# A change to a kernel

A Trainium2 kernel in raw Bass. Each change is traced through the code before it is run; then its result is given, and at the end why.

## The inputs

From the reference program:

~~~python
D_MODEL = 1024
BATCH = 1
SEQ = 256
DEPTH = 1
CONV_WIDTH = 512
CONV_K = 3
N_HEADS = 8
HEAD_DIM = 64
V_DIM = 2 * HEAD_DIM
ATTN_QK = N_HEADS * 2 * HEAD_DIM
ATTN_V = N_HEADS * V_DIM
Q_BLOCK = 128
N_BUCKETS = 32
MAX_DISTANCE = 128
N_EXPERTS = 32
TOP_K = 4
D_EXPERT = D_MODEL
SWIGLU_ALPHA = 1.702
SWIGLU_LIMIT = 7.0
MOE_BLOCK = 256
D_IN = 3 * CONV_WIDTH + 2 * ATTN_QK + ATTN_V + 2 * D_MODEL
EPS = 1e-6
kernel_name = "hybrid_conv_diffattn_moe_adaln_block"
_drawn_inputs = setup_inputs
def setup_inputs(seed: int = 0) -> dict:
    key = jax.random.key(seed)
    ks = jax.random.split(key, 32)
    f32 = jnp.float32
    L = DEPTH
    def nrm(k, shape, scale):
        return jax.random.normal(k, shape, f32) * scale
    return {
        'x': nrm(ks[0], (BATCH, SEQ, D_MODEL), 1.0),
        'c': nrm(ks[1], (BATCH, D_MODEL), 1.0),
        'w_ada': nrm(ks[2], (L, D_MODEL, 6 * D_MODEL), 0.5 * D_MODEL ** -0.5),
        'b_ada': nrm(ks[3], (L, 6 * D_MODEL), 0.02),
        'norm1_g': 1.0 + nrm(ks[4], (L, D_MODEL), 0.02),
        'norm2_g': 1.0 + nrm(ks[5], (L, D_MODEL), 0.02),
        'w_in': nrm(ks[6], (L, D_MODEL, D_IN), D_MODEL ** -0.5),
        'conv_w': nrm(ks[7], (L, CONV_K, CONV_WIDTH), CONV_K ** -0.5),
        'conv_b': nrm(ks[8], (L, CONV_WIDTH), 0.02),
        'w_out_conv': nrm(ks[9], (L, CONV_WIDTH, D_MODEL), CONV_WIDTH ** -0.5),
        'lambda_q1': nrm(ks[10], (L, HEAD_DIM), 0.1),
        'lambda_k1': nrm(ks[11], (L, HEAD_DIM), 0.1),
        'lambda_q2': nrm(ks[12], (L, HEAD_DIM), 0.1),
        'lambda_k2': nrm(ks[13], (L, HEAD_DIM), 0.1),
        'subln_g': 1.0 + nrm(ks[14], (L, V_DIM), 0.02),
        'w_o_attn': nrm(ks[15], (L, ATTN_V, D_MODEL), ATTN_V ** -0.5),
        'w_merge': nrm(ks[16], (L, D_MODEL, D_MODEL), D_MODEL ** -0.5),
        'w_router': nrm(ks[17], (L, D_MODEL, N_EXPERTS), D_MODEL ** -0.5),
        'b_router': nrm(ks[18], (L, N_EXPERTS), 0.01),
        'w_gate_up': nrm(ks[19], (L, N_EXPERTS, D_MODEL, 2 * D_EXPERT), D_MODEL ** -0.5),
        'b_gate_up': nrm(ks[20], (L, N_EXPERTS, 2 * D_EXPERT), 0.02),
        'w_down': nrm(ks[21], (L, N_EXPERTS, D_EXPERT, D_MODEL), D_EXPERT ** -0.5),
        'b_down': nrm(ks[22], (L, N_EXPERTS, D_MODEL), 0.02),
        'rel_bias_table': nrm(ks[23], (N_BUCKETS, N_HEADS), 0.5),
        'normf_g': 1.0 + nrm(ks[24], (D_MODEL,), 0.02),
    }
def setup_inputs(seed=0):
    import zlib
    import numpy as np
    out = dict(_drawn_inputs(seed))
    spreads = {}
    factors = {'norm1_g': 4.313,
     'norm2_g': 27.712,
     'conv_b': 57.152,
     'lambda_q1': 200.0,
     'lambda_q2': 200.0,
     'subln_g': 179.748,
     'b_router': 56.64,
     'b_gate_up': 64.0,
     'b_down': 200.0,
     'normf_g': 24.77,
     'lambda_k2': 6.813,
     'rel_bias_table': 7.046}
    for name, (base, spread) in spreads.items():
        noise = np.random.default_rng([zlib.crc32(name.encode()), seed]).standard_normal(out[name].shape)
        drawn = base * np.exp(spread * noise) if base else spread * noise
        out[name] = __import__('jax').numpy.asarray(drawn.astype(out[name].dtype))
    for name, factor in factors.items():
        out[name] = (out[name] * factor).astype(out[name].dtype)
    return out
~~~

## The kernel

This version passes the check below. Parts that the changes do not touch are left out, as marked.

~~~python
import math
from contextlib import ExitStack
import numpy as np
import concourse.bass as bass
from concourse import mybir
F32 = mybir.dt.float32
F32R = mybir.dt.float32r
I32 = mybir.dt.int32
ALU = mybir.AluOpType
ACT = mybir.ActivationFunctionType
AX = mybir.AxisListType.X
P = 128
D = 1024
S = 256
KD = D // P
T = S // P
CONV = 512
KC = CONV // P
H = 8
HD = 64
VD = 2 * HD
NB = 32
MAX_DISTANCE = 128
E = 32
# ... lines 25 to 30 left out
LAM_INIT = 0.8 - 0.6 * math.exp(-0.3 * 0)
MASKED = -3.0e38
TAKEN = 3.0e38
SLOT = 2048
# ... lines 35 to 40 left out
V_G1, V_G2, V_CB, V_CW, V_SUB, V_C = 0, 8, 16, 20, 32, 33
NVEC = 41
M_SH1, M_SC1, M_SH2, M_SC2 = 0, 8, 24, 32
C_ID, C_TRI, C_ONE, C_IOTA, C_THR, C_PAIR, C_FLIP = 0, 128, 256, 384, 448, 452, 454
# ... lines 45 to 47 left out
PANEL_COL = {CB: 0, CC: 512, CU: 1024, Q0: 1536, Q1: 2048, K0: 2560, K1: 3072, V0: 3584, V1: 4096,
# ... lines 49 to 80 left out
class Steps:
# ... lines 82 to 85 left out
    def done(self, ins):
        self.n += 1
        return ins.then_inc(self.sem, 1)
    def wait(self):
        self.eng.wait_ge(self.sem, self.value())
def dap(ap, offset, dims):
    return bass.AP(tensor=ap.tensor, offset=ap.offset + offset, ap=dims)
def block_kernel(nc, x, c, w_ada, b_ada, norm1_g, norm2_g, w_in, conv_w, conv_b, w_out_conv,
# ... lines 94 to 96 left out
    with ExitStack() as ctx:
# ... lines 98 to 108 left out
        x_sb = sb("x_sb", T * D)[:, :].rearrange("p (t n) -> p t n", t=T)
# ... lines 110 to 133 left out
        w_hi = [at(f"w_hi{n}", o_w[2 * n], SLOT, F32R)[:, :].rearrange("p (k n) -> p k n", k=4) for n in range(2)]
        w_lo = [at(f"w_lo{n}", o_w[2 * n + 1], SLOT, F32R)[:, :].rearrange("p (k n) -> p k n", k=4) for n in range(2)]
        x_hi = at("x_hi", o_hh, 2048, F32R)[:, :].rearrange("p (k n) -> p k n", k=KD)
        x_lo = at("x_lo", o_hl, 2048, F32R)[:, :].rearrange("p (k n) -> p k n", k=KD)
# ... lines 138 to 148 left out
        xn = r_xn[:, :].rearrange("p (t n) -> p t n", t=T)
# ... lines 150 to 158 left out
        hankel = r_gb[:, :].rearrange("p (h n) -> p h n", h=H)
# ... lines 160 to 163 left out
        bada = r_bada[:, :].rearrange("p (b n) -> p b n", b=4)
# ... lines 165 to 169 left out
        hot = r_conv[0:NB, 128:512]
        g_sb = r_conv[0:H, 512:896]
        rows = r_conv[0:NVEC, 896:1024]
        cs32 = r_cu[:, 1288:1544].rearrange("p (k n) -> p k n", k=KD)
        lam_rows = r_conv[0:1, 1280:1536].rearrange("p (a n) -> p a n", a=4)
        table = r_conv[0:NB, 1536:1544]
        lam_s = r_conv[0:1, 1544:1552]
        csig = r_conv[:, 1552:1560]
# ... lines 178 to 192 left out
        ident = cst[:, C_ID:C_ID + 128]
        tri = cst[:, C_TRI:C_TRI + 128]
        ones = cst[:, C_ONE:C_ONE + 128]
# ... lines 196 to 203 left out
        vecT = piece(NVEC)
# ... lines 205 to 207 left out
        wr = piece(KD * E).rearrange("p (k n) -> p k n", k=KD)
        wra = piece(KD * E).rearrange("p (k n) -> p k n", k=KD)
        wsh = piece(E)
        brb = piece(E)
        stat = piece(8)
# ... lines 213 to 216 left out
        nlam = piece(1)
# ... lines 218 to 236 left out
        ps = ctx.enter_context(nc.psum_tensor("ps", [P, 8, 512], F32))
        scratch = nc.dram_tensor("bias_rows", (H, 384), F32, kind="Internal").ap()
        first_landed = [sem(f"first{n}_landed") for n in range(KD)]
        stage_landed = [sem(f"stage{n}_landed") for n in range(WIDE)]
        slot_landed = [sem(f"slot{n}_landed") for n in range(NSLOT + TWICE)]
        ada_used, up_used, down_used = sem("ada_used"), sem("up_used"), sem("down_used")
        x_landed, rows_landed, ada_b_landed = sem("x_landed"), sem("rows_landed"), sem("ada_b_landed")
        ada_rest_landed = sem("ada_rest_landed")
        bada_cleared = sem("bada_cleared")
        bias_in, bias_out, bias_back = sem("bias_in"), sem("bias_out"), sem("bias_back")
        wr_landed, late_landed, nf_landed = sem("wr_landed"), sem("late_landed"), sem("nf_landed")
        vec_turned, vec_ready = sem("vec_turned"), sem("vec_ready")
        c_ready, lam_landed, lam_exp, lam_ready, lam_out = (sem("c_ready"), sem("lam_landed"), sem("lam_exp"),
                                                          sem("lam_ready"), sem("lam_out"))
        csig_ready = sem("csig_ready")
        g_made, g_ready, flip_done, flip_read, bias_whole = (sem("g_made"), sem("g_ready"), sem("flip_done"),
                                                             sem("flip_read"), sem("bias_whole"))
        sumsq, xn_ready, x_turned = sem("sumsq"), sem("xn_ready"), sem("x_turned")
        xT_act, xT_dve = sem("xT_act"), sem("xT_dve")
        mod_ready, mod_turned, modT_ready = sem("mod_ready"), sem("mod_turned"), sem("modT_ready")
        gate_rows, gates_ready, a1_ready = sem("gate_rows"), sem("gates_ready"), sem("a1_ready")
        half_done, hi_ready, lo_ready = sem("half_done"), sem("hi_ready"), sem("lo_ready")
        h_hi_ready, h_lo_ready, conv_hi, conv_lo = sem("h_hi_ready"), sem("h_lo_ready"), sem("conv_hi"), sem("conv_lo")
# ... lines 260 to 287 left out
        r_x_ready, r_o_ready, r_x1_ready, r_fin_ready = (
            sem("r_x_ready"), sem("r_o_ready"), sem("r_x1_ready"), sem("r_fin_ready"))
# ... lines 290 to 299 left out
        def wait_front_used(eng, what):
            if what[0] == "ada":
                eng.wait_ge(ada_used, KD * what[1] + what[2] + 1)
            else:
                eng.wait_ge(lo_ready, what[1] + 1)
        def wait_product(eng, p, h):
            eng.wait_ge(half_done, 2 * LAST_CHUNK[p] + h + 1)
# ... lines 307 to 313 left out
        def front_source(what):
# ... lines 315 to 318 left out
            if p in PANEL_COL:
                w, col = win, PANEL_COL[p]
            else:
                w = {OC0: w_out_conv, OC1: w_out_conv, WO0: w_o_attn, WO1: w_o_attn, MG0: w_merge, MG1: w_merge}[p]
                w, col = w[0].rearrange("(k p) n -> p k n", p=P), 512 * (p in (OC1, WO1, MG1))
# ... lines 324 to 326 left out
        def _(sp):
# ... lines 328 to 335 left out
            for t in range(T):
                sp.dma_start(x_sb[:, t, :], x_dram[t]).then_inc(x_landed, 16)
            sp.dma_start(cst[:, :], consts[:, 0:C_FLIP]).then_inc(rows_landed, 16)
            def ada_half(half):
                for c in range(4):
                    n = 4 * half + c
                    if n >= 5:
                        sp.wait_ge(ada_used, n - 4)
# ... lines 344 to 348 left out
                    if n == 0:
                        for i, v in enumerate((lambda_q1, lambda_k1, lambda_q2, lambda_k2)):
                            sp.dma_start(lam_rows[:, i, :], v).then_inc(lam_landed, 16)
                        sp.dma_start(table, rel_bias_table).then_inc(bias_in, 16)
                        sp.dma_start(hot, buckets).then_inc(bias_in, 16)
                        sp.dma_start(flip, consts[:, C_FLIP:C_FLIP + 128]).then_inc(bias_in, 16)
                    if n == 1:
                        sp.wait_ge(bada_cleared, 1)
                        for g in range(2):
                            sp.dma_start(bada[32 * g:32 * g + 32, 0:2, :],
                                         dap(b_ada, 1024 * g, [[0, 32], [512, 2], [1, 512]])).then_inc(ada_b_landed, 16)
            ada_half(0)
            for n, what in enumerate(STREAM):
# ... lines 362 to 369 left out
                if early == 0:
                    sp.wait_ge(x_turned, 1)
                elif early == 1:
                    sp.wait_ge(h_hi_ready, 2)
                    sp.wait_ge(h_lo_ready, 2)
                elif early == 2:
                    sp.wait_ge(scores_read, H)
# ... lines 377 to 384 left out
            for j in range(len(EARLY), NSLOT + TWICE):
# ... lines 386 to 389 left out
                elif j < 9 + STAGE:
                    sp.wait_ge(lo_ready, STAGE_LAST[j - 9] + 1)
                elif j < 11 + STAGE:
                    sp.wait_ge(half_done, 2 * (len(CHUNKS) - 1))
# ... lines 394 to 424 left out
        def _(pool):
            own = Steps(pool, pool_step)
            def root(dst, src, n, t=0):
                w = slice(t, t + src.shape[1])
                own.done(nc.gpsimd.tensor_scalar(padded[:, w], src, 1.0 / n, EPS, ALU.mult, ALU.add))
                own.wait()
                return nc.gpsimd.tensor_tensor(dst, padded[:, w], minus_half[:, w], ALU.pow)
            def root_of_halves(t):
                own.done(nc.gpsimd.tensor_tensor(stat[:, 4 + t:5 + t], stat[:, 4 + t:5 + t], stat[:, 6 + t:7 + t],
                                                 ALU.add))
                own.wait()
                return root(stat[:, 2 + t:3 + t], stat[:, 4 + t:5 + t], D, t)
            nc.gpsimd.memset(r_bada[:, 0:1024], 0.0).then_inc(bada_cleared, 1)
            own.done(nc.gpsimd.memset(minus_half, -0.5))
            pool.wait_ge(sumsq, 2)
            root(stat[:, 2:4], stat[:, 0:2], D).then_inc(r_x_ready, 1)
            pool.wait_ge(flip_read, 4)
            nc.gpsimd.affine_select(out=bias_t, in_=bias_t, compare_op=ALU.is_ge, fill=MASKED, base=P,
                                    pattern=[[0, H], [-1, S]], channel_multiplier=1).then_inc(bias_whole, 1)
            for h in range(H):
# ... lines 445 to 448 left out
            pool.wait_ge(scores_done, H)
            pool.wait_ge(o_turned, H)
            nc.gpsimd.memset(bgu, 0.0).then_inc(kv_dead, 1)
            pool.wait_ge(pT_ready, H)
            pool.wait_ge(o_ready, H)
# ... lines 454 to 459 left out
            for t in range(T):
                nc.gpsimd.tensor_copy(acc[:, t, :], x_sb[:, t, :]).then_inc(acc_started, 1)
            for t in range(T):
                pool.wait_ge(fin_sumsq, 2 * t + 2)
                root_of_halves(t).then_inc(r_fin_ready, 1)
        @block.tensor
# ... lines 466 to 482 stand in the diff
                wait_chunk(pe, ("ada", b, k))
                buf = front_chunk(STREAM.index(("ada", b, k)))[0]
                for g in range(4):
                    m = pe.matmul(ps[32 * g:32 * g + 32, 6, :], cs32[:, k, :], buf[:, 512 * g:512 * g + 512],
                                  start=(k == 0), stop=(k == KD - 1))
                m.then_inc(ada_used, 1)
# ... lines 489 to 495 stand in the diff
                for r in range(4):
                    m = pe.matmul(ps[32 * r:32 * r + 32, 6, :], cs32[:, 2 * c + r // 2, :],
                                  ada_first[4 * half + c][:, 512 * r:512 * r + 512], start=(c == 0), stop=(c == 3))
                m.then_inc(ada_used, 1)
            def mod_turn(b):
                for j in range(4):
                    row = mod[b][:, j * P:j * P + P]
                    if b < 2:
                        m = pe.matmul(ps[:, 7, 2 * j:2 * j + 2], row, pair_sum, start=True, stop=True)
# ... lines 505 to 515 stand in the diff
                    hi, lo = x_hi, x_lo
                    pe.wait_ge(h_lo_ready, 1 if n < 3 else 2)
                elif p in (OC0, OC1):
                    hi, lo = b_hi, b_lo
                    pe.wait_ge(conv_lo, 1)
                elif p in (WO0, WO1):
                    hi, lo = o_hi, o_lo
                    pe.wait_ge(oT_ready, H)
                else:
                    hi, lo = x_hi, x_lo
                    pe.wait_ge(m_lo, 2 * j + 2)
                pe.wait_ge(lo_ready, n + 1)
                wh, wl = w_hi[n % 2], w_lo[n % 2]
                ends = n == LAST_CHUNK[p]
                for h in range(2):
                    bank = panel_bank(p, h)
                    if n in (1, 2):
                        pe.wait_ge(xT_act, 2)
                        pe.wait_ge(xT_dve, 2)
                    elif j == 0 and p > Q0:
                        wait_evacuated(pe, Q0 if p == Q1 else p - 1, h)
# ... lines 537 to 542 stand in the diff
                        parts = [(ps[:, bank, :], x_part[:, 4 * j + k, toks], w_part[:, k, :])
                                 for k in range(4) for x_part, w_part in ((hi, wh), (hi, wl), (lo, wh))]
                        groups = [parts]
                    else:
                        groups = []
                        for blk in range(2):
                            col = (2 * h + blk) * P
                            groups.append([(ps[:, bank, blk * S:blk * S + S], w_part[:, k, col:col + P],
                                            x_part[:, 4 * j + k, :])
                                           for k in range(4) for w_part, x_part in ((wh, hi), (wh, lo), (wl, hi))])
                    for group in groups:
                        for i, (out_ap, lhs, rhs) in enumerate(group):
                            first = group is groups[0] and j == 0 and i == 0
                            last = group is groups[-1] and ends and i == len(group) - 1
                            m = pe.matmul(out_ap, lhs, rhs, start=first, stop=last, skip_group_check=True)
                    m.then_inc(half_done, 1)
            def attention(n):
                if n < H:
# ... lines 561 to 568 left out
                    for m in range(2):
                        q, k = qT[HD * m:HD * m + HD, n, :], kT[HD * m:HD * m + HD, n, :]
                        pe.matmul(ps[:, 2 + m, 0:P], q[:, 0:P], k[:, 0:P], start=True, stop=True)
                        mm = pe.matmul(ps[:, 2 + m, P:P + S], q[:, P:S], k, start=True, stop=True)
                    mm.then_inc(scores_done, 1)
                if 1 <= n <= H:
# ... lines 575 to 577 left out
                    for j in range(3):
                        mm = pe.transpose(ps[:, 4, j * P:j * P + P], attn[:, j * P:j * P + P], ident)
                    mm.then_inc(attn_turned, 1)
                if 2 <= n <= H + 1:
# ... lines 582 to 592 left out
                if 3 <= n <= H + 2:
# ... lines 594 to 597 left out
                    for t in range(T):
                        mm = pe.transpose(ps[:, 7, t * P:t * P + P], o_n[:, t, :], ident)
                    mm.then_inc(o_turned, 1)
            def mod_step(n):
                if n < 2:
                    pe.wait_ge(mod_ready, n + 3)
                    pe.wait_ge(oT_ready, H)
                    pe.wait_ge(modT_ready, n + 2)
# ... lines 606 to 609 left out
                if n == 2:
                    pe.wait_ge(modT_ready, 4)
                else:
                    pe.wait_ge(gates_ready, 1)
                for half in range(2):
                    r = 32 * (g + half)
                    mm = pe.matmul(ps[:, 6 + half, :], ones[r:r + 1, :], mod[b][r:r + 1, :], start=True, stop=True)
                mm.then_inc(gate_rows, 1)
            def turn_x1(half, t):
                pe.wait_ge(x1_ready, 2 * half + t + 1)
                for k in range(4):
                    mm = pe.transpose(ps[:, 2 + 2 * t + half, k * P:k * P + P],
                                      x_sb[:, t, 512 * half + k * P:512 * half + k * P + P], ident)
                mm.then_inc(x1_turned, 1)
            def route(half, t):
# ... lines 625 to 628 left out
                for k in range(4 * half, 4 * half + 4):
                    mm = pe.matmul(ps[:, 6 + t, 0:E], x1T[:, k, t * P:t * P + P], wra[:, k, :],
                                   start=(k == 0), stop=(k == KD - 1))
                if half:
                    mm.then_inc(logits_done, 1)
            for n in range(len(CHUNKS)):
# ... lines 635 to 644 stand in the diff
                    pe.wait_ge(bias_back, 16)
                    for b in range(4):
                        pe.matmul(ps[:, 2 + b, :], flip, hankel[:, 2 * b:2 * b + 2, :], start=True,
                                  stop=True).then_inc(flip_done, 1)
                for kind, step in AFTER.get(n, []):
                    if kind == "att":
                        attention(step)
                    else:
                        mod_step(step)
                if n == ROUTER_BIAS:
                    pe.wait_ge(wra_ready, 1)
                    pe.wait_ge(gates_ready, 2)
                    pe.matmul(ps[:, 7, 0:E], ones, wsh, start=True, stop=True).then_inc(bias_r_done, 1)
# ... lines 658 to 667 left out
            def gate_up_bias(i):
                pe.wait_ge(gu_free, i + 1)
                pe.wait_ge(sel_ready, i + 1)
                for j in range(2):
                    for g in range(2):
                        col = 1024 * g + 512 * j
                        pe.matmul(ps[CAP * g:CAP * g + CAP, j, :], sel, bgu[:, col:col + 512],
# ... lines 675 to 679 left out
            pe.matmul(ps[:, 2, E:2 * E], ones, mask[:, 0, :], start=True, stop=False)
            pe.matmul(ps[:, 2, E:2 * E], tri, mask[:, 1, :], start=False, stop=True).then_inc(pos_done, 1)
            pe.matmul(ps[:, 3, 0:E], ones, mask[:, 0, :], start=True, stop=False)
            pe.matmul(ps[:, 3, 0:E], ones, mask[:, 1, :], start=False, stop=True).then_inc(pos_done, 1)
# ... lines 684 to 712 left out
            def pair(m, last):
                for p in range(2):
# ... lines 715 to 722 left out
                    for k in range(KD):
# ... lines 724 to 727 left out
                        for j in range(2):
                            for g in range(2):
                                col = 1024 * g + 512 * j
# ... lines 731 to 770 left out
            for n, (half, t, bank) in enumerate(LAST_PARTS):
# ... lines 772 to 775 left out
        def _(act):
            own = Steps(act, act_step)
            act.dma_start(rows[V_C:V_C + KD, :], c[0].rearrange("(k n) -> k n", n=P)).then_inc(rows_landed, 16)
            act.dma_start(rows[V_G1:V_G1 + KD, :], norm1_g[0].rearrange("(k n) -> k n", n=P)).then_inc(rows_landed, 16)
            act.dma_start(rows[V_G2:V_G2 + KD, :], norm2_g[0].rearrange("(k n) -> k n", n=P)).then_inc(rows_landed, 16)
# ... lines 781 to 783 left out
            act.dma_start(rows[V_SUB:V_SUB + 1, :], subln_g).then_inc(rows_landed, 16)
            for t in range(T):
                act.wait_ge(x_landed, 16 * T)
                act.activation(xn[:, t, :], x_sb[:, t, :], ACT.Square, accum_out=stat[:, t:t + 1]).then_inc(sumsq, 1)
            act.wait_ge(vec_ready, 1)
# ... lines 789 to 796 stand in the diff
                               ACT.Copy).then_inc(xT_act, 1)
            def h_parts(half):
                act.wait_ge(a1_ready, half + 1)
                act.wait_ge(xT_act, 2)
                act.wait_ge(xT_dve, 2)
                for k in range(4 * half, 4 * half + 4):
                    ins = act.activation(x_hi[:, k, :], hT[:, k, :], ACT.Identity, scale=a1[:, k:k + 1],
                                         bias=modT[:, M_SH1 + k:M_SH1 + k + 1])
                ins.then_inc(h_hi_ready, 1)
            def split(n):
                wait_chunk(act, ("w", n))
                if n >= 2:
                    act.wait_ge(half_done, 2 * (n - 2) + 2)
                src = front_chunk(STREAM.index(("w", n)))[0][:, :].rearrange("p (k n) -> p k n", k=4)
                act.activation(w_hi[n % 2], src, ACT.Copy).then_inc(hi_ready, 1)
# ... lines 812 to 835 left out
            def attention(n):
                if n < H:
                    act.wait_ge(scores_read, n + 1)
                    for s in range(4):
                        b, m = s // 2, s % 2
                        seg = logit[:, m, 0:P] if b == 0 else logit[:, m, P:P + S]
# ... lines 842 to 844 left out
                if 1 <= n <= H:
# ... lines 846 to 849 left out
                if 2 <= n <= H + 1:
                    act.wait_ge(pv_done, n - 1)
                    for t in range(T):
                        ins = own.done(act.activation(junk[:, 0:P], ps[:, 5, t * P:t * P + P], ACT.Square,
                                                      accum_out=oss[:, t:t + 1]))
                        own.wait()
                    act.activation(junk[:, P:P + 1], junk[:, 0:1], ACT.Copy).then_inc(osq_done, 1)
# ... lines 857 to 873 stand in the diff
                        evacuate(p, h)
# ... lines 875 to 881 stand in the diff
                        act.activation(bias_t[:, 2 * b:2 * b + 2, :],
                                       ps[:, 2 + b, :].rearrange("p (h n) -> p h n", h=2),
                                       ACT.Copy).then_inc(flip_read, 1)
                for kind, step in AFTER.get(n, []):
                    if kind == "att":
                        attention(step)
# ... lines 888 to 896 left out
                if p in (WO0, WO1) and n == LAST_CHUNK[p]:
                    for q in (2 * (p == WO1), 2 * (p == WO1) + 1):
                        act.wait_ge(m_ready, q + 1)
                        act.activation(x_hi[:, 2 * q:2 * q + 2, :], mT[:, 2 * q:2 * q + 2, :],
                                       ACT.Copy).then_inc(m_hi, 1)
            act.activation(scrap[:, 0:1], ones[:, 0:1], ACT.Exp)
            for half in range(2):
                for t in range(T):
# ... lines 905 to 907 left out
                    act.activation(junk2, x_sb[:, t, 512 * half:512 * half + 512], ACT.Square,
                                   accum_out=stat[:, 4 + 2 * half + t:5 + 2 * half + t]).then_inc(x1_sumsq, 1)
# ... lines 910 to 921 left out
            act.dma_start(nfb, dap(normf_g, 0, [[0, P], [1, D]])).then_inc(nf_landed, 16)
# ... lines 923 to 936 left out
            for n, (half, t, bank) in enumerate(LAST_PARTS):
# ... lines 938 to 940 left out
                act.activation(junk2, acc[:, t, 512 * half:512 * half + 512], ACT.Square,
                               accum_out=stat[:, 4 + 2 * half + t:5 + 2 * half + t]).then_inc(fin_sumsq, 1)
        @block.vector
        def _(v):
            own = Steps(v, dve_step)
            def normalise(dst, src, r):
# ... lines 947 to 977 stand in the diff
                if b >= 2:
                    v.wait_ge(ada_rest_landed, 64)
                v.tensor_tensor(mod[b], ps[:, 6, :], bada[:, b, :], ALU.add).then_inc(mod_ready, 1)
            def mod_cols(b):
                v.wait_ge(mod_turned, b + 1)
                if b < 2:
                    dst = modT[:, 0:16].rearrange("p (g h j) -> p g h j", g=2, h=2)[:, :, b, :]
                    src = ps[:, 7, 0:8].rearrange("p (j g) -> p g j", g=2)
                else:
                    dst = modT[:, 16 * (b - 1):16 * b].rearrange("p (g j) -> p g j", g=4)
                    src = ps[:, 7, :].rearrange("p (j g r) -> p g j r", j=4, r=32)[:, :, :, 0]
                v.tensor_copy(dst, src).then_inc(modT_ready, 1)
            def scale1(half):
                v.wait_ge(modT_ready, half + 1)
                ks = slice(4 * half, 4 * half + 4)
                v.scalar_tensor_tensor(out=a1[:, ks], in0=modT[:, M_SC1 + 4 * half:M_SC1 + 4 * half + 4], scalar=1.0,
                                       in1=vecT[:, V_G1 + 4 * half:V_G1 + 4 * half + 4],
                                       op0=ALU.add, op1=ALU.mult).then_inc(a1_ready, 1)
                v.wait_ge(a1_ready, half + 1)
            def h_parts(half):
                v.wait_ge(xT_act, 2)
                v.wait_ge(xT_dve, 2)
                for k in range(4 * half, 4 * half + 4):
                    own.done(v.tensor_scalar(h_sb[:, k, :], hT[:, k, :], a1[:, k:k + 1],
                                             modT[:, M_SH1 + k:M_SH1 + k + 1], ALU.mult, ALU.add))
                own.wait()
                v.wait_ge(h_hi_ready, half + 1)
                ks = slice(4 * half, 4 * half + 4)
                v.tensor_tensor(x_lo[:, ks, :], h_sb[:, ks, :], x_hi[:, ks, :], ALU.subtract).then_inc(h_lo_ready, 1)
            def split(n):
                v.wait_ge(hi_ready, n + 1)
                src = front_chunk(STREAM.index(("w", n)))[0][:, :].rearrange("p (k n) -> p k n", k=4)
                v.tensor_tensor(w_lo[n % 2], src, w_hi[n % 2], ALU.subtract).then_inc(lo_ready, 1)
            def attention(n, between):
                if n < H:
# ... lines 1013 to 1021 left out
                    own.wait()
# ... lines 1023 to 1026 left out
                if 3 <= n <= H + 2:
                    h = n - 3
                    v.wait_ge(oT_hi, h + 1)
                    v.scalar_tensor_tensor(out=o_lo[:, h, :], in0=ps[:, 7, 0:S], scalar=sub[:, 0:1],
                                           in1=o_hi[:, h, :], op0=ALU.mult, op1=ALU.subtract).then_inc(oT_ready, 1)
                if n < H:
                    v.wait_ge(exp_done, n + 1)
                    own.done(v.reciprocal(inv, sums))
                    own.wait()
                    own.done(v.tensor_scalar(inv[:, 1:4:2], inv[:, 1:4:2], nlam, None, ALU.mult))
                    own.wait()
# ... lines 1038 to 1041 left out
                    own.wait()
                    if n >= 1:
                        v.wait_ge(attn_turned, n)
                    for b in range(2):
                        ins = v.scalar_tensor_tensor(out=attn[:, segs[b]], in0=logit[:, 0, segs[b]],
# ... lines 1047 to 1063 left out
            def router_weights():
                v.wait_ge(modT_ready, 4)
                own.done(v.scalar_tensor_tensor(out=a2, in0=modT[:, M_SC2:M_SC2 + KD], scalar=1.0,
                                                in1=vecT[:, V_G2:V_G2 + KD], op0=ALU.add, op1=ALU.mult))
                own.wait()
                v.wait_ge(wr_landed, 32)
                own.done(v.tensor_tensor(wra, wr, modT[:, M_SH2:M_SH2 + KD].unsqueeze(2).broadcast_to([P, KD, E]),
                                         ALU.mult))
                own.wait()
                own.done(v.tensor_reduce(wsh, wra.rearrange("p k n -> p n k"), AX, ALU.add))
                own.wait()
                v.tensor_tensor(wra, wr, a2.unsqueeze(2).broadcast_to([P, KD, E]), ALU.mult).then_inc(wra_ready, 1)
            def conv_u(h):
# ... lines 1077 to 1081 left out
                v.tensor_tensor(cu[:, 2 * h:2 * h + 2, 2:2 + S], ps[:, h, :].rearrange("p (b n) -> p b n", b=2),
                                cT[:, 2 * h:2 * h + 2, :], ALU.mult).then_inc(bank_free[h], 1)
            def conv_tap(j):
                wait_evacuated(v, CU, 0)
                wait_evacuated(v, CU, 1)
                own.wait()
                for k in range(KC):
                    w = vecT[:, V_CW + j * KC + k:V_CW + j * KC + k + 1]
                    tap = cu[:, k, j:j + S]
                    if j == 0:
                        own.done(v.tensor_scalar(cT[:, k, :], tap, w, vecT[:, V_CB + k:V_CB + k + 1],
                                                 ALU.mult, ALU.add))
                    else:
                        own.done(v.scalar_tensor_tensor(out=cT[:, k, :], in0=tap, scalar=w, in1=cT[:, k, :],
                                                        op0=ALU.mult, op1=ALU.add))
            def merge_a(p, h):
                q = 2 * (p == OC1) + h
                wait_product(v, p, h)
                v.tensor_tensor(mT[:, 2 * q:2 * q + 2, :], ps[:, h, :].rearrange("p (b n) -> p b n", b=2),
                                ga[:, 2 * q:2 * q + 2, :], ALU.mult).then_inc(bank_free[h], 1)
            def merge_b(p, h):
# ... lines 1103 to 1105 left out
                v.tensor_tensor(g, ps[:, h, :].rearrange("p (b n) -> p b n", b=2), g, ALU.mult).then_inc(bank_free[h], 1)
                wait_evacuated(v, p, h)
                v.tensor_tensor(mT[:, 2 * q:2 * q + 2, :], mT[:, 2 * q:2 * q + 2, :], g, ALU.add).then_inc(m_ready, 1)
            def merged_lo(q):
                v.wait_ge(m_hi, q + 1)
                v.tensor_tensor(x_lo[:, 2 * q:2 * q + 2, :], mT[:, 2 * q:2 * q + 2, :], x_hi[:, 2 * q:2 * q + 2, :],
                                ALU.subtract).then_inc(m_lo, 1)
            def residual(half, t):
                n, cols = 2 * half + t, slice(512 * half, 512 * half + 512)
                p = (MG0, MG1)[half]
                tmp = r_cu[:, 512:1024] if n % 2 else r_cu[:, 1032:1544]
                wait_product(v, p, t)
                v.tensor_tensor(tmp, ps[:, t, :], g1b[:, cols], ALU.mult).then_inc(bank_free[t], 1)
                wait_evacuated(v, p, t)
                v.tensor_tensor(x_sb[:, t, cols], x_sb[:, t, cols], tmp, ALU.add).then_inc(x1_ready, 1)
# ... lines 1121 to 1132 stand in the diff
                what = STREAM.index(("w", n))
                if STREAM[what + 1:what + 2] and STREAM[what + 1][0] == "ada" and STREAM[what + 1][2] == KD - 1:
                    mod_rows(STREAM[what + 1][1] + 1)
                ends = n == LAST_CHUNK[p]
                for h in range(2 if ends else 0):
                    if p == CU:
                        conv_u(h)
                    elif p in (OC0, OC1):
                        merge_a(p, h)
                    elif p in (WO0, WO1):
                        merge_b(p, h)
                    elif p == MG0:
                        residual(0, h)
# ... lines 1146 to 1155 stand in the diff
                if ends and p in (WO0, WO1):
                    for q in (2 * (p == WO1), 2 * (p == WO1) + 1):
                        merged_lo(q)
                for kind, step in steps:
                    if kind == "att":
                        attention(step, split_next)
                    else:
                        mod_step(step)
                if n in CONV_TAPS:
                    conv_tap(CONV_TAPS.index(n))
                if n == CONV_TAPS[-1]:
                    own.wait()
                    v.tensor_tensor(bT, bT, cT, ALU.mult).then_inc(conv_ready, 1)
                if n == ROUTER_WEIGHTS:
                    router_weights()
                if n == BDOWN_SCALED:
                    v.wait_ge(late_landed, 32)
                    v.wait_ge(gates_ready, 2)
                    v.tensor_tensor(y2[0:E, :], y2[0:E, :], g2b[0:E, :], ALU.mult).then_inc(y_ready, 1)
                if n == ROUTER_BIAS + 1:
                    v.wait_ge(bias_r_done, 1)
                    v.tensor_tensor(brb, brb, ps[:, 7, 0:E], ALU.add).then_inc(bias_r_ready, 1)
# ... lines 1178 to 1180 left out
            v.tensor_copy(x1T[:, 4:8, P:S], ps[:, 5, :].rearrange("p (k n) -> p k n", k=4)).then_inc(x1T_dve, 1)
            def select(e):
                src = ident[:, bass.ds(e, 1)] if not isinstance(e, int) else ident[:, e:e + 1]
                v.tensor_copy(sel, src.broadcast_to([P, CAP])).then_inc(sel_ready, 1)
            select(0)
            v.tensor_copy(scrap[:, 1:2], ones[:, 0:1]).then_inc(gu_free, 1)
            for t in range(T):
                own.done(v.memset(lg[t][:, E:E + TOPK], TAKEN))
                own.done(v.memset(rep[:, t, TOPK:8], TAKEN))
            for t in range(T):
                v.wait_ge(logits_done, t + 1)
                v.wait_ge(r_x1_ready, t + 1)
                own.done(v.scalar_tensor_tensor(out=lg[t][:, 0:E], in0=ps[:, 6 + t, 0:E], scalar=stat[:, 2 + t:3 + t],
                                                in1=brb, op0=ALU.mult, op1=ALU.add))
            own.wait()
            for t in range(T):
                own.done(v.max(top[:, t, :], lg[t][:, 0:E]))
            own.wait()
            own.done(v.tensor_copy(rep[:, :, 0:TOPK], top[:, :, 0:TOPK]))
            v.tensor_scalar(ntop, top[:, :, 0], -1.0, None, ALU.mult).then_inc(lg_ready, 1)
            own.wait()
            for t in range(T):
                own.done(v.match_replace(left[:, t, :], rep[:, t, :], lg[t], -TAKEN))
            own.wait()
# ... lines 1205 to 1209 left out
            own.wait()
            own.done(v.tensor_reduce(wsum, ex, AX, ALU.add))
            own.wait()
            own.done(v.reciprocal(wsum, wsum))
            own.wait()
            for t in range(T):
                v.tensor_scalar(comb[:, t, :], ex[:, t, :], wsum[:, t:t + 1], None, ALU.mult).then_inc(comb_ready, 1)
# ... lines 1217 to 1219 left out
            own.wait()
# ... lines 1221 to 1225 left out
            def tokens_in():
# ... lines 1227 to 1230 left out
                for qs in (slice(0, 2), slice(2, 4)):
                    own.done(v.tensor_tensor(dst[:, qs], src[:, qs], per_chunk(a2, qs), ALU.mult))
                    own.wait()
                    v.tensor_tensor(dst[:, qs], dst[:, qs], per_chunk(modT[:, M_SH2:M_SH2 + KD], qs),
                                    ALU.add).then_inc(xg_ready, 1)
# ... lines 1236 to 1238 left out
            own.wait()
            own.done(v.tensor_scalar(over[:, 0:ROUNDS - 1], thr, cntm, None, ALU.is_lt))
            own.wait()
            own.done(v.tensor_reduce(last_f, over[:, 0:ROUNDS - 1], AX, ALU.add))
            own.wait()
            own.done(v.tensor_scalar(last_f, last_f, float(E // 2), float(E // 2 - 1), ALU.mult, ALU.add))
            own.wait()
# ... lines 1246 to 1250 left out
            v.tensor_copy(st[0:E, :], ps[0:E, 7, 0:S]).then_inc(st_ready, 1)
            v.wait_ge(st_ready, 1)
            v.tensor_copy(scrap[:, 2:3], ones[:, 0:1]).then_inc(acc_ready, 1)
            v.wait_ge(acc_started, T)
            own.wait()
            def accumulate(m):
                for t in range(T):
                    v.wait_ge(scatter_done, 2 * m + t + 1)
                    ins = v.tensor_tensor(acc[:, t, :], acc[:, t, :],
# ... lines 1260 to 1263 left out
            def pair(m, last):
                for p in range(2):
# ... lines 1266 to 1277 left out
                    if p == 1:
                        v.wait_ge(wp_turned, m + 1)
                        v.tensor_copy(st, ps[:, 7, 0:S]).then_inc(st_ready, 1)
# ... lines 1281 to 1292 left out
                    own.wait()
                    v.wait_ge(sig_ready, i + 1)
                    v.tensor_tensor(act_sb, lin, sig, ALU.mult).then_inc(act_ready, 1)
# ... lines 1296 to 1301 left out
                    for half in range(2):
                        rows_in = slice(CAP * half, CAP * half + CAP)
                        ins = v.tensor_tensor(y2[CAP * p:CAP * p + CAP, 512 * half:512 * half + 512],
# ... lines 1305 to 1315 left out
            for n, (half, t, bank) in enumerate(LAST_PARTS):
                part = acc[:, t, 512 * half:512 * half + 512]
                v.wait_ge(last_scatter, n + 1)
                v.tensor_tensor(part, part, ps[:, bank, :], ALU.add).then_inc(fin_ready, 1)
            v.wait_ge(nf_landed, 16)
            for n in range(2 * T):
# ... lines 1322 to 1324 left out
                v.scalar_tensor_tensor(out=acc[:, t, cols], in0=acc[:, t, cols], scalar=stat[:, 2 + t:3 + t],
                                       in1=nfb[:, cols], op0=ALU.mult, op1=ALU.mult).then_inc(y_out, 1)
# ... lines 1327 to 1332 left out
def constants():
# ... lines 1334 to 1343 left out
    hot = (distance_bucket(dist)[None, :] == np.arange(NB)[:, None]).astype(np.float32)
# ... lines 1345 to 1348 left out
def kernel(**inputs):
# ... lines 1350 to 1352 left out
    cst, hot = constants()
# ... lines 1354 to 1362 left out
~~~

## The check

Each version is built for the chip and then run in the instruction-level simulator with its race detector on. The run must end, and the outputs must be finite and agree with the reference within bounds. A version can fail by a data race, a semaphore race, a deadlock, NaN or inf, wrong values, a read of memory that it has not written, or a refusal by the build. The simulator fills memory that was never written with NaN and refuses most reads of bytes that still belong to an earlier tile.

## Change 1, to the kernel above

~~~diff
--- before.py
+++ after.py
@@ -466,17 +466,20 @@
         def _(pe):
             pe.wait_ge(rows_landed, 16 * 7)
             pe.transpose(ps[:, 7, 0:NVEC], rows, ident[0:NVEC, 0:NVEC]).then_inc(vec_turned, 1)
-            pe.wait_ge(bias_in, 48)
-            pe.matmul(ps[0:H, 6, 0:384], table, hot, start=True, stop=True).then_inc(g_made, 1)
-            for t in range(T):
-                pe.wait_ge(xn_ready, t + 1)
-                for k in range(KD):
-                    m = pe.transpose(ps[:, 2 + k // 2, (k % 2) * S + t * P:(k % 2) * S + t * P + P],
-                                     xn[:, t, k * P:k * P + P], ident)
-            m.then_inc(x_turned, 1)
-            pe.wait_ge(lam_out, 1)
-            pe.wait_ge(vec_ready, 1)
-            pe.matmul(ps[:, 7, 0:1], ones[0:1, :], lam_s[:, 4:5], start=True, stop=True).then_inc(lam_ready, 1)
+            def turn_x():
+                for t in range(T):
+                    pe.wait_ge(xn_ready, t + 1)
+                    for k in range(KD):
+                        m = pe.transpose(ps[:, 2 + k // 2, (k % 2) * S + t * P:(k % 2) * S + t * P + P],
+                                         xn[:, t, k * P:k * P + P], ident)
+                m.then_inc(x_turned, 1)
+            def bias_rows():
+                pe.wait_ge(bias_in, 48)
+                pe.wait_ge(modT_ready, 1)
+                pe.matmul(ps[0:H, 7, 128:512], table, hot, start=True, stop=True).then_inc(g_made, 1)
+            def lam_column():
+                pe.wait_ge(lam_out, 1)
+                pe.matmul(ps[:, 7, 16:17], ones[0:1, :], lam_s[:, 4:5], start=True, stop=True).then_inc(lam_ready, 1)
             def ada_chunk(b, k):
                 if k == 0:
                     pe.wait_ge(mod_ready, b + 1)
@@ -489,7 +492,6 @@
             def ada_first_chunk(half, c):
                 if c == 0 and half == 0:
                     pe.wait_ge(c_ready, 1)
-                    pe.wait_ge(g_ready, 1)
                 elif c == 0:
                     pe.wait_ge(mod_ready, 1)
                 pe.wait_ge(first_landed[4 * half + c], 32)
@@ -505,11 +507,34 @@
                     else:
                         m = pe.transpose(ps[:, 7, j * P:j * P + P], row, ident)
                 m.then_inc(mod_turned, 1)
-            for c in range(4):
-                ada_first_chunk(0, c)
+            ada_first_chunk(0, 0)
+            turn_x()
+            ada_first_chunk(0, 1)
+            ada_first_chunk(0, 2)
+            ada_first_chunk(0, 3)
+            pe.wait_ge(vec_ready, 1)
             pe.wait_ge(mod_ready, 1)
-            pe.wait_ge(lam_ready, 2)
             mod_turn(0)
+            def product_by_pass(n):
+                pe.wait_ge(h_hi_ready, 1 if n < 3 else 2)
+                pe.wait_ge(hi_ready, n + 1)
+                wh, wl = w_hi[n % 2], w_lo[n % 2]
+                for step, (w_part, x_part) in enumerate(((wh, x_hi), (wh, x_lo), (wl, x_hi))):
+                    if step == 1:
+                        pe.wait_ge(h_lo_ready, 1 if n < 3 else 2)
+                    if step == 2:
+                        pe.wait_ge(lo_ready, n + 1)
+                    for h in range(2):
+                        for blk in range(2):
+                            col = (2 * h + blk) * P
+                            for k in range(4):
+                                m = pe.matmul(ps[:, h, blk * S:blk * S + S], w_part[:, k, col:col + P],
+                                              x_part[:, 4 * (n == 3) + k, :],
+                                              start=(n == 0 and step == 0 and blk == 0 and k == 0),
+                                              stop=(n == 3 and step == 2 and blk == 1 and k == 3),
+                                              skip_group_check=True)
+                        if step == 2:
+                            m.then_inc(half_done, 1)
             def product(n):
                 p, j = CHUNKS[n]
                 if p in PANEL_COL:
@@ -537,6 +562,7 @@
                     if n == 2 and h == 1:
                         pe.wait_ge(mod_ready, 2)
                         pe.wait_ge(modT_ready, 1)
+                        pe.wait_ge(lam_ready, 2)
                         mod_turn(1)
                     if p in (V0, V1, MG0, MG1):
                         toks = slice(h * P, h * P + P)
@@ -635,10 +661,16 @@
                 what = STREAM.index(("w", n)) + 1
                 if what < len(STREAM) and STREAM[what][0] == "ada":
                     ada_chunk(*STREAM[what][1:])
-                if n in (1, 2):
-                    ada_first_chunk(1, 2 * n - 2)
-                    ada_first_chunk(1, 2 * n - 1)
-                product(n)
+                if n == 1:
+                    bias_rows()
+                    lam_column()
+                if n == 2:
+                    for c in range(4):
+                        ada_first_chunk(1, c)
+                if n in (0, 3):
+                    product_by_pass(n)
+                else:
+                    product(n)
                 if n == FLIP_AFTER:
                     wait_evacuated(pe, V0, 0)
                     wait_evacuated(pe, V0, 1)
@@ -789,8 +821,6 @@
             act.activation(csig, vecT[:, V_C:V_C + KD], ACT.Sigmoid).then_inc(csig_ready, 1)
             act.wait_ge(lam_exp, 1)
             act.activation(lam_s[:, 2:4], lam_s[:, 0:2], ACT.Exp).then_inc(lam_exp, 1)
-            act.wait_ge(g_ready, 1)
-            act.dma_start(scratch, g_sb).then_inc(bias_out, 16)
             act.wait_ge(x_turned, 1)
             for b in (1, 3):
                 act.activation(hT[:, 2 * b:2 * b + 2, :], ps[:, 2 + b, :].rearrange("p (k n) -> p k n", k=2),
@@ -857,17 +887,9 @@
                 if 3 <= n <= H + 2:
                     act.wait_ge(o_turned, n - 2)
                     act.activation(o_hi[:, n - 3, :], ps[:, 7, 0:S], ACT.Copy, scale=sub[:, 0:1]).then_inc(oT_hi, 1)
+            h_parts(0)
             split(0)
-            h_parts(0)
-            act.wait_ge(bias_out, 16)
-            act.wait_ge(ada_used, 4)
-            act.dma_start(hankel, dap(scratch, 0, [[1, P], [384, H], [1, S]])).then_inc(bias_back, 16)
             split(1)
-            for g in range(4):
-                act.dma_start(bada[32 * g:32 * g + 32, 2:4, :],
-                              dap(b_ada, SLOT + 512 * g, [[0, 32], [SLOT, 2], [1, 512]])).then_inc(ada_rest_landed, 16)
-            act.dma_start(wr, w_router[0].rearrange("(k p) n -> p k n", p=P)).then_inc(wr_landed, 16)
-            act.dma_start(brb, dap(b_router, 0, [[0, P], [1, E]])).then_inc(wr_landed, 16)
             for n, (p, j) in enumerate(CHUNKS):
                 if n == LAST_CHUNK[p]:
                     for h in range(2):
@@ -875,7 +897,21 @@
                 if n + 2 < len(CHUNKS):
                     split(n + 2)
                 if n == 1:
+                    act.wait_ge(g_ready, 1)
+                    act.dma_start(scratch, g_sb).then_inc(bias_out, 16)
                     h_parts(1)
+                if n == 2:
+                    act.wait_ge(bias_out, 16)
+                    act.wait_ge(ada_used, 4)
+                    act.dma_start(hankel, dap(scratch, 0, [[1, P], [384, H], [1, S]])).then_inc(bias_back, 16)
+                if n == 3:
+                    for g in range(4):
+                        act.dma_start(bada[32 * g:32 * g + 32, 2:4, :],
+                                      dap(b_ada, SLOT + 512 * g,
+                                          [[0, 32], [SLOT, 2], [1, 512]])).then_inc(ada_rest_landed, 16)
+                if n == 5:
+                    act.dma_start(wr, w_router[0].rearrange("(k p) n -> p k n", p=P)).then_inc(wr_landed, 16)
+                    act.dma_start(brb, dap(b_router, 0, [[0, P], [1, E]])).then_inc(wr_landed, 16)
                 if n == FLIP_AFTER:
                     for b in range(4):
                         act.wait_ge(flip_done, b + 1)
@@ -947,31 +983,32 @@
                 return v.tensor_scalar(dst, src, r, None, ALU.mult)
             v.wait_ge(vec_turned, 1)
             v.tensor_copy(vecT, ps[:, 7, 0:NVEC]).then_inc(vec_ready, 1)
+            v.wait_ge(csig_ready, 1)
+            own.done(v.tensor_tensor(csig, csig, vecT[:, V_C:V_C + KD], ALU.mult))
+            own.wait()
+            v.tensor_copy(cs32, csig.unsqueeze(2).broadcast_to([P, KD, 32])).then_inc(c_ready, 1)
+            v.wait_ge(r_x_ready, 1)
+            for t in range(T):
+                normalise(xn[:, t, :], x_sb[:, t, :], stat[:, 2 + t:3 + t]).then_inc(xn_ready, 1)
             v.wait_ge(lam_landed, 64)
             lam = lam_rows.rearrange("p (a b) n -> p a b n", b=2)
             own.done(v.tensor_tensor(lam[:, :, 0, :], lam[:, :, 0, :], lam[:, :, 1, :], ALU.mult))
             own.wait()
             v.tensor_reduce(lam_s[:, 0:2], lam[:, :, 0, :], AX, ALU.add).then_inc(lam_exp, 1)
-            v.wait_ge(g_made, 1)
-            v.tensor_copy(g_sb, ps[0:H, 6, 0:384]).then_inc(g_ready, 1)
-            v.wait_ge(csig_ready, 1)
-            own.done(v.tensor_tensor(csig, csig, vecT[:, V_C:V_C + KD], ALU.mult))
-            own.wait()
-            v.tensor_copy(cs32, csig.unsqueeze(2).broadcast_to([P, KD, 32])).then_inc(c_ready, 1)
-            v.wait_ge(r_x_ready, 1)
-            for t in range(T):
-                normalise(xn[:, t, :], x_sb[:, t, :], stat[:, 2 + t:3 + t]).then_inc(xn_ready, 1)
-            v.wait_ge(lam_exp, 2)
-            own.done(v.tensor_tensor(lam_s[:, 4:5], lam_s[:, 3:4], lam_s[:, 2:3], ALU.subtract))
-            own.wait()
-            v.tensor_scalar(lam_s[:, 4:5], lam_s[:, 4:5], -LAM_INIT, None, ALU.add).then_inc(lam_out, 1)
-            v.wait_ge(lam_ready, 1)
-            v.tensor_copy(nlam, ps[:, 7, 0:1]).then_inc(lam_ready, 1)
             v.tensor_scalar(sub, vecT[:, V_SUB:V_SUB + 1], 1.0 - LAM_INIT, None, ALU.mult)
             v.wait_ge(x_turned, 1)
             for b in (0, 2):
                 v.tensor_copy(hT[:, 2 * b:2 * b + 2, :],
                               ps[:, 2 + b, :].rearrange("p (k n) -> p k n", k=2)).then_inc(xT_dve, 1)
+            v.wait_ge(lam_exp, 2)
+            own.done(v.tensor_tensor(lam_s[:, 4:5], lam_s[:, 3:4], lam_s[:, 2:3], ALU.subtract))
+            own.wait()
+            v.tensor_scalar(lam_s[:, 4:5], lam_s[:, 4:5], -LAM_INIT, None, ALU.add).then_inc(lam_out, 1)
+            def bias_and_lam():
+                v.wait_ge(g_made, 1)
+                v.wait_ge(lam_ready, 1)
+                v.tensor_copy(g_sb, ps[0:H, 7, 128:512]).then_inc(g_ready, 1)
+                v.tensor_copy(nlam, ps[:, 7, 16:17]).then_inc(lam_ready, 1)
             def mod_rows(b):
                 v.wait_ge(ada_used, 4 * (b + 1) if b < 2 else KD * b)
                 v.wait_ge(ada_b_landed, 32)
@@ -1121,12 +1158,16 @@
             mod_rows(0)
             mod_cols(0)
             scale1(0)
+            h_parts(0)
             split(0)
-            h_parts(0)
             split(1)
             for n, (p, j) in enumerate(CHUNKS):
                 if n == 1:
+                    bias_and_lam()
                     mod_rows(1)
+                    mod_cols(1)
+                    scale1(1)
+                    h_parts(1)
                 def split_next():
                     if n + 2 < len(CHUNKS):
                         split(n + 2)
@@ -1146,10 +1187,6 @@
                 steps = AFTER.get(n, [])
                 if not steps or steps[0][0] != "att":
                     split_next()
-                if n == 1:
-                    mod_cols(1)
-                    scale1(1)
-                    h_parts(1)
                 if n == CONV_LO:
                     v.wait_ge(conv_hi, 1)
                     v.tensor_tensor(b_lo, bT, b_hi, ALU.subtract).then_inc(conv_lo, 1)
~~~

### Trace

1. The hunks, in order.
- PE head: the x transposes become `turn_x`; `bias_rows` moves its output from `ps[0:H, 6, 0:384]` to `ps[0:H, 7, 128:512]` behind `modT_ready` 1; `lam_column` moves to `ps[:, 7, 16:17]` and drops `vec_ready`.
- `ada_first_chunk`: the wait on `g_ready` goes.
- PE start: `turn_x` follows `ada_first_chunk(0, 0)`; `mod_turn(0)` waits on `vec_ready` instead of `lam_ready` 2; new `product_by_pass` (banks 0, 1; `hi_ready`, `lo_ready`, `h_hi_ready`, `h_lo_ready`, `half_done`).
- `product`: `mod_turn(1)` also waits on `lam_ready` 2.
- PE loop: bias and lambda matmuls at n=1, all four `ada_first_chunk(1, c)` at n=2, `product_by_pass` at n=0, 3.
- ACT head: the `scratch` store leaves.
- ACT start: `h_parts(0)` before `split(0)`; the `hankel`, `bada`, `wr`, `brb` loads leave.
- ACT loop: `scratch` at n=1, `hankel` at n=2, `bada[:, 2:4]` at n=3, `wr`, `brb` at n=5.
- Vector head: reordered; new `bias_and_lam`.
- Vector start and loop: `h_parts(0)` before `split(0)`; at n=1 `bias_and_lam`, `mod_rows(1)`, `mod_cols(1)`, `scale1(1)`, `h_parts(1)` stand before `split_next`.
- Vector loop end: the old n=1 block after `split_next()` is removed.

2. Can the start block itself? PE chunk (0,0) needs `c_ready`: Vector gives it after `csig_ready`, which ACT gives after `vec_ready`. `turn_x` needs `xn_ready` 2, given by Vector after `r_x_ready` from Pool (`sumsq` 2). ACT waits `lam_exp` 1, given by Vector before its `x_turned` wait; Vector waits `lam_exp` 2, which ACT gives before its own `x_turned` wait. `lam_landed` comes from SP at n == 0, ahead of any `ada_used` wait. Every one of these waits has an earlier producer.

3. Bank 7 in the start. The `rows` transpose writes columns 0:41, Vector reads them and raises `vec_ready`; `pe.wait_ge(vec_ready, 1)` stands before `mod_turn(0)`. `mod_cols(0)` reads `ps[:, 7, 0:8]` and raises `modT_ready` to 1; `bias_rows` waits on that, and `lam_column` follows it on the PE queue. `bias_and_lam` waits on both `g_made` 1 and `lam_ready` 1 before either read, so no read overlaps a write of bank 7. The `nlam` copy takes `lam_ready` to 2, and `mod_turn(1)` waits for 2; the `g_sb` copy precedes it on the Vector queue. The two increments of `lam_ready` are chained, PE first. Columns 128:512, 16:17 and 0:8 are disjoint, each a single matmul with `start=True`. Bank 7 is ordered.

4. Bank 6. `g` no longer lives there, so the removed `g_ready` wait guards nothing. The half-1 group starts behind `pe.wait_ge(mod_ready, 1)`. `mod_rows(1)` waits `ada_used` ≥ `4 * (b + 1)` = 8: four increments from half 0, four from half 1, the latter now all at PE trip n=2, ahead of `product(2)`.

5. Accumulation in `product_by_pass`. For n=0, `start` is true at step 0, blk 0, k 0, once for h=0 and once for h=1, so once per bank. The Trainium skill, "PSUM — Partial Sum Buffer", states that such a matmul clears the written bits of the whole bank and that a later matmul overwrites where the bit is clear; blk 1 uses columns 256:512, disjoint from blk 0, so it overwrites first and then adds. n=3 uses `x_part[:, 4 + k, :]` with no start and adds. `half_done` still rises twice per chunk. `x_lo` is read behind `h_lo_ready`, `wl` behind `lo_ready` ≥ n+1. The sums are the same three products as before.

6. The order on each queue around n=1, 2.
- PE: `product_by_pass(0)`; n=1: `bias_rows`, `lam_column`, `product(1)`; n=2: four `ada_first_chunk(1, c)`, `product(2)`; n=3: `ada_chunk(1, 0)`, then `product_by_pass(3)`.
- Vector: `h_parts(0)`, `split(0)`, `split(1)` (`lo_ready` = 2); n=0: `split_next` gives `split(2)`, `lo_ready` = 3; n=1: `bias_and_lam`, `mod_rows(1)`, `mod_cols(1)`, `scale1(1)`, `h_parts(1)`, then `split(3)`.
- ACT: `h_parts(0)`, `split(0)`, `split(1)`; n=0: `split(2)` behind `half_done` 2; n=1: `split(3)` behind `half_done` 4, the `scratch` store behind `g_ready`, `h_parts(1)`.

7. Does `product(1)` or `product(2)` need something Vector gives only after its n=1 block? `product(1)` waits `h_lo_ready` 1 and `lo_ready` 2, both given before the loop. `product(2)` waits `h_lo_ready` 1 and `lo_ready` 3; `split(2)` runs at Vector n=0, provided `AFTER.get(0)` does not begin with "att" (the table is left out; in that case `split_next` is handed to `attention`). `split(2)` needs `hi_ready` 3, from ACT behind `half_done` 2, given by `product_by_pass(0)`. Neither product depends on the moved block for its weights.

8. The chain through `mod_turn(1)`. Vector passes `bias_and_lam` once PE trip 1 has run its first two matmuls (`lam_out` was given before the loop). `mod_rows(1)` waits `ada_used` 8, reached at PE n=2 before `product(2)`; `first_landed[4..7]` depends on SP's `ada_used` ≥ n−4, at most 3, given by half 0. `mod_ready` becomes 2. At h=1 of `product(2)` PE finds `mod_ready` 2, `modT_ready` 1, `lam_ready` 2, runs `mod_turn(1)`, and `mod_cols(1)` proceeds. `scale1(1)` takes `a1_ready` to 2.

9. Vector `h_parts(1)` waits `h_hi_ready` 2. ACT reaches its `h_parts(1)` after `split(3)`, which needs `half_done` 4 (from `product(1)`) and `wait_chunk(act, ("w", 3))`. Could that load wait on `lo_ready` that Vector has not yet given? `wait_front_used` waits `lo_ready` ≥ chunk+1 of an earlier weight chunk in the slot; for chunk 3 any such user could only be an earlier chunk, at most 2, needing at most 3, which is reached. `h_hi_ready` then reaches 2, `h_lo_ready` 2, Vector's `split(3)` finds `hi_ready` 4, and `product_by_pass(3)` has all four waits met. The chain has no cycle.

10. Overwrites of `w_hi`, `w_lo`. `w_hi[1]` for chunk 3 waits `half_done` 4, the end of chunk 1; `w_lo[1]` follows through `hi_ready`. For chunk 2, `half_done` 2 sits on the last matmul of step 2; the Trainium skill, "TensorE: Matmul & The Clock Gate", states that matmuls finish in program order, so all readers of `w_hi[0]` and `w_lo[0]` are done.

11. The moved DMAs. `scratch` is stored behind `g_ready`, read behind `bias_out` 16; `hankel` keeps `ada_used` 4 and is consumed behind `bias_back`; `bada[:, 2:4]` behind `ada_rest_landed` 64; `wr`, `brb` behind `wr_landed` 32. All move later. `hot`, `g_sb`, `table`, `lam_s` in `r_conv` now live until later, and `hankel` in `r_gb` is written later; the lines that place those regions and their later tenants are left out. Visible bounds: the reads of `hot`, `table`, `lam_s[:, 4:5]` complete before `product(1)`; the `scratch` store is confirmed at ACT n=2, before any evacuation of later chunks on ACT.

12. Weighing. No printed line leaves a wait unmet or an access unordered. The riskiest new access is `mod_turn(1)` writing bank 7 against the reads in `bias_and_lam`, closed by `pe.wait_ge(lam_ready, 2)`. The remaining exposure is the longer life of `g_sb` and `hot`, and the later `hankel` write, against aliases that are not printed. The forecast is a pass.

Verdict before the run: it passes the check (chance of passing: 66 in 100).

### Result

The version passed the check. It also gave the right result on a Trainium2 chip.

## Why change 1 passed

A near version failed with a data race:

~~~text
PsumBankConflict: PSUM bank conflict (core 0): DVE READ(ps) and the earlier PE WRITE(ps) both use PSUM bank 7, partitions 0-31, and nothing orders them: the earlier instruction is PE instruction #87 and engine DVE is only synchronized with PE instructions through #86.
Prior Instruction I-985 :  PE Matmult wait:S[lam_out]>=1 out=[dt.float32@ps_set+3600:[[4096, 128], [1, 1]]] in=[dt.float32@r_conv_62_set+1548:[[2048, 1], [1, 1]], dt.float32@cst_59_set+256:[[454, 1], [1, 128]]] start_tensor_calc=True stop_tensor_calc=True tile_size=(32, 128) tile_position=(0, 0)  update:S[lam_ready]++1
[cut]
~~~

From that version to this one:

~~~diff
--- before.py
+++ after.py
@@ -476,5 +476,5 @@
             def bias_rows():
                 pe.wait_ge(bias_in, 48)
-                pe.wait_ge(vec_ready, 1)
+                pe.wait_ge(modT_ready, 1)
                 pe.matmul(ps[0:H, 7, 128:512], table, hot, start=True, stop=True).then_inc(g_made, 1)
             def lam_column():
@@ -563,4 +563,5 @@
                         pe.wait_ge(mod_ready, 2)
                         pe.wait_ge(modT_ready, 1)
+                        pe.wait_ge(lam_ready, 2)
                         mod_turn(1)
                     if p in (V0, V1, MG0, MG1):
@@ -1006,6 +1007,6 @@
             def bias_and_lam():
                 v.wait_ge(g_made, 1)
+                v.wait_ge(lam_ready, 1)
                 v.tensor_copy(g_sb, ps[0:H, 7, 128:512]).then_inc(g_ready, 1)
-                v.wait_ge(lam_ready, 1)
                 v.tensor_copy(nlam, ps[:, 7, 16:17]).then_inc(lam_ready, 1)
             def mod_rows(b):
~~~

The change puts two single matmuls next to each other in PSUM bank 7: `bias_rows`, moved there from bank 6, writes `ps[0:H, 7, 128:512]`, and `lam_column`, next on the PE queue, writes `ps[:, 7, 16:17]`. Their columns are disjoint, but that does not separate the engines. The Trainium skill, "PSUM — Partial Sum Buffer", states that two engines on one bank and 32-partition quadrant collide even on different columns; the message applies the same rule.

In the near version `v.wait_ge(lam_ready, 1)` stood between the two copies. The message names the writer: the matmul that waits on `lam_out` and raises `lam_ready`, PE instruction #87, while DVE is synchronized only through #86. The reader's line is cut off, but the numbers fix it. The PE instruction just before the lambda matmul is the `bias_rows` matmul, which raises `g_made`, and the one Vector read that stood after the wait on `g_made` and before the wait on `lam_ready` is `v.tensor_copy(g_sb, ps[0:H, 7, 128:512])`. It reads partitions 0 to 7, inside the quadrant 0-31. Moving the wait above that copy puts both reads behind both writes.

The other two hunks write out the outer edges directly and do not touch the reported pair (their absence alone: not run). Other waits already imply both orders: `product_by_pass(0)` waits on `h_hi_ready`, which follows `a1_ready` and so `modT_ready` 1, and `mod_turn(1)` waits on `mod_ready` 2, which `mod_rows(1)` raises after `bias_and_lam` on the Vector queue. `pe.wait_ge(modT_ready, 1)` holds both matmuls behind the read of `ps[:, 7, 0:8]` in `mod_cols(0)`. `pe.wait_ge(lam_ready, 2)` holds `mod_turn(1)` behind the `nlam` copy, which follows the `g_sb` copy on the Vector queue.

The trace in hindsight. The forecast was right. Step 3 decided it: both waits stand before either read of bank 7, with `modT_ready` 1 before and `lam_ready` 2 after. One detail of step 3 is false: columns 0:8 are written not by a single matmul but by the four matmuls of `mod_turn`, two columns each and each with `start=True, stop=True`; the order of bank 7 is unaffected. Step 12 ranked `mod_turn(1)` as the riskiest access; the near run failed instead on the lambda matmul against a Vector read, which step 3 had closed. Step 7 rested on the unprinted `AFTER` table, step 8 on the unprinted loads behind `first_landed`, step 9 on a guess at which chunk last used the slot of chunk 3, and step 11 on unprinted aliases of `r_conv` and `r_gb`. The pass under the race detector settles these for the check; the chip run gave the right result separately.

To carry over. When small matmul outputs are moved into one PSUM bank, check that every Vector or Scalar read of that bank waits for all PE writes that can be in flight there, not only the write of its own columns, and that the next PE write waits for the last read.
